# A change to a kernel

A Trainium2 kernel in Tile. Each change is traced through the code before it is run; then its result is given, and at the end why.

## The inputs

From the reference program:

~~~python
D_MODEL = 1024
BATCH = 1
SEQ = 512
DEPTH = 2
N_EVEN = (DEPTH + 1) // 2
N_ODD = DEPTH // 2
D_A = D_MODEL // 2
D_B = D_MODEL // 2
CONV_A = 31
CONV_B = 3
D_IN_EVEN = 2 * D_A + 3 * D_B
D_RNN = D_MODEL
RNN_BLOCK = 256
RNN_HEADS = D_RNN // RNN_BLOCK
CONV_C = 4
LRU_C = 8.0
N_EXPERTS = 16
N_EXPERT_GROUPS = 4
EXPERTS_PER_GROUP = N_EXPERTS // N_EXPERT_GROUPS
TOP_K = 2
D_EXPERT = D_MODEL
MOE_BLOCK = 128
LN_EPS = 1e-5
ALPHA = (2.0 * DEPTH) ** 0.25
BETA = (8.0 * DEPTH) ** -0.25
kernel_name = "hybrid_conformer_shortconv_rglru_grouped_moe_deepnorm"
_drawn_inputs = setup_inputs
def setup_inputs(seed: int = 0) -> dict:
    key = jax.random.key(seed)
    ks = jax.random.split(key, 26)
    nrm = lambda k, shape, s: jax.random.normal(k, shape, jnp.float32) * s
    a0 = jax.random.uniform(ks[19], (N_ODD, D_RNN), jnp.float32, 0.9, 0.999)
    s0 = a0 ** (1.0 / LRU_C)
    lam = jnp.log(s0) - jnp.log1p(-s0)
    return {
        "x": nrm(ks[0], (BATCH, SEQ, D_MODEL), 1.0),
        "ln1_g": 1.0 + nrm(ks[1], (DEPTH, D_MODEL), 0.02),
        "ln1_b": nrm(ks[2], (DEPTH, D_MODEL), 0.02),
        "ln2_g": 1.0 + nrm(ks[3], (DEPTH, D_MODEL), 0.02),
        "ln2_b": nrm(ks[4], (DEPTH, D_MODEL), 0.02),
        "even_w_in": nrm(ks[5], (N_EVEN, D_MODEL, D_IN_EVEN), D_MODEL ** -0.5),
        "even_a_dw": nrm(ks[6], (N_EVEN, CONV_A, D_A), CONV_A ** -0.5),
        "even_a_dw_b": nrm(ks[7], (N_EVEN, D_A), 0.02),
        "even_a_ln_g": 1.0 + nrm(ks[8], (N_EVEN, D_A), 0.02),
        "even_a_ln_b": nrm(ks[9], (N_EVEN, D_A), 0.02),
        "even_b_dw": nrm(ks[10], (N_EVEN, CONV_B, D_B), CONV_B ** -0.5),
        "even_w_out": nrm(ks[11], (N_EVEN, D_A + D_B, D_MODEL), BETA * (D_A + D_B) ** -0.5),
        "odd_w_in": nrm(ks[12], (N_ODD, D_MODEL, 2 * D_RNN), D_MODEL ** -0.5),
        "odd_c_dw": nrm(ks[13], (N_ODD, CONV_C, D_RNN), CONV_C ** -0.5),
        "odd_c_dw_b": nrm(ks[14], (N_ODD, D_RNN), 0.02),
        "odd_w_gate_a": nrm(ks[15], (N_ODD, RNN_HEADS, RNN_BLOCK, RNN_BLOCK), RNN_BLOCK ** -0.5),
        "odd_b_gate_a": nrm(ks[16], (N_ODD, RNN_HEADS, RNN_BLOCK), 0.02),
        "odd_w_gate_x": nrm(ks[17], (N_ODD, RNN_HEADS, RNN_BLOCK, RNN_BLOCK), RNN_BLOCK ** -0.5),
        "odd_b_gate_x": nrm(ks[18], (N_ODD, RNN_HEADS, RNN_BLOCK), 0.02),
        "odd_lam": lam,
        "odd_w_out": nrm(ks[20], (N_ODD, D_RNN, D_MODEL), BETA * D_RNN ** -0.5),
        "w_router": nrm(ks[21], (D_MODEL, N_EXPERTS), D_MODEL ** -0.5),
        "b_router": nrm(ks[22], (N_EXPERTS,), 0.01),
        "moe_w1": nrm(ks[23], (DEPTH, N_EXPERTS, D_MODEL, D_EXPERT), D_MODEL ** -0.5),
        "moe_w3": nrm(ks[24], (DEPTH, N_EXPERTS, D_MODEL, D_EXPERT), D_MODEL ** -0.5),
        "moe_w2": nrm(ks[25], (DEPTH, N_EXPERTS, D_EXPERT, D_MODEL), BETA * D_EXPERT ** -0.5),
    }
def setup_inputs(seed=0):
    import zlib
    import numpy as np
    out = dict(_drawn_inputs(seed))
    spreads = {}
    factors = {'even_a_ln_g': 3.03, 'even_a_ln_b': 4.335, 'odd_b_gate_a': 32.962, 'odd_b_gate_x': 8.0}
    for name, (base, spread) in spreads.items():
        noise = np.random.default_rng([zlib.crc32(name.encode()), seed]).standard_normal(out[name].shape)
        drawn = base * np.exp(spread * noise) if base else spread * noise
        out[name] = __import__('jax').numpy.asarray(drawn.astype(out[name].dtype))
    for name, factor in factors.items():
        out[name] = (out[name] * factor).astype(out[name].dtype)
    return out
~~~

## The kernel

This version passes the check below. Parts that the changes do not touch are left out, as marked.

~~~python
import math
from collections import deque
from contextlib import ExitStack
import concourse.bass as bass
import concourse.tile as tile
from concourse import mybir
from concourse.bass import ds
from concourse.masks import make_identity
from concourse._compat import with_exitstack
F32 = mybir.dt.float32
F32R = mybir.dt.float32r
BF = mybir.dt.bfloat16
I32 = mybir.dt.int32
AF = mybir.ActivationFunctionType
OP = mybir.AluOpType
AX = mybir.AxisListType
P = 128
T = 512
NT = T // P
D = 1024
KD = D // P
HALF = 512
E = 16
NG = 4
EPG = E // NG
EPS = 1e-5
ALPHA = 4.0 ** 0.25
LRU_C = 8.0
NV = 42
NW = 12
def pt(ap, p=P):
    return ap.rearrange("(k p) n -> p k n", p=p)
class Stream:
    def __init__(self, k, cap):
        self.k, self.cap = k, cap
        self.queue, self.live, self.ready = deque(), deque(), deque()
        self.lead = 0
        self.low(k.nc.vector)
    def plan(self, n, src):
        self.queue.append((n, src))
    def plan_cols(self, w, c):
        self.plan(KD, pt(w)[:, :, c * P:(c + 1) * P])
    def plan_rows(self, w, k):
        self.plan(1, pt(w)[:, k:k + 1])
    def plan_expert(self, w1, w3, w2):
        for h in range(2):
            for k in range(0, KD, 2):
                for w in (w1, w3):
                    self.plan(2, pt(w)[:, k:k + 2, h * HALF:(h + 1) * HALF])
        for k in range(KD):
            self.plan_rows(w2, k)
    def pump(self, cap=None):
        while self.queue and len(self.live) < (self.cap if cap is None else cap):
            n, src = self.queue.popleft()
            raw = self.k.V([P, n, D // n], F32, "raw")
            self.k.nc.sync.dma_start(raw, src)
            self.live.append((n, raw))
    def split(self):
        if not self.live:
            self.pump(1)
        n, raw = self.live.popleft()
        wh = self.k.V([P, n, D // n], F32R, "wh")
        wl = self.k.V([P, n, D // n], F32R, "wl")
        self.k.nc.scalar.activation(wh, raw, AF.Copy)
        self.lo[0].tensor_tensor(wl, raw, wh.bitcast(F32), op=OP.subtract)
        self.lo.rotate(-1)
        self.pump()
        return wh, wl
    def low(self, *engines):
        self.lo = deque(engines)
    def get(self):
        w = self.ready.popleft() if self.ready else self.split()
        self.ahead()
        return w
    def ahead(self):
        while len(self.ready) < self.lead and (self.live or self.queue):
            self.ready.append(self.split())
class Trunk:
    def __init__(self, ctx, tc, I, out, dbg=None):
        self.tc, self.nc, self.I, self.out = tc, tc.nc, I, out
        self.dbg = dbg or {}
        self.cp = ctx.enter_context(tc.tile_pool(name="consts", bufs=1))
        self.vp = ctx.enter_context(tc.tile_pool(name="vp", bufs=NV))
        self.wp = ctx.enter_context(tc.tile_pool(name="wp", bufs=NW))
        self.sp = ctx.enter_context(tc.tile_pool(name="small", bufs=3))
        self.pp = ctx.enter_context(tc.tile_pool(name="psum", bufs=8, space=bass.MemoryType.PSUM))
        self.n = 0
        self.kept = None
        self.ws = Stream(self, 4)
    def nm(self, s):
        self.n += 1
        return f"{s}{self.n}"
    def take(self, pool, shape, dt, s, tag):
        if self.kept is None:
            return pool.tile(list(shape), dt, name=self.nm(s), tag=tag)
        key = (tag, s, tuple(shape))
        if key not in self.kept:
            self.kept[key] = pool.tile(list(shape), dt, name=self.nm(s), tag=tag)
        return self.kept[key]
    def V(self, shape, dt=F32, s="v"):
        return self.take(self.vp, shape, dt, s, "v")
    def W(self, shape, dt=F32, s="w"):
        return self.take(self.wp, shape, dt, s, "w")
    def bank(self, shape=(P, HALF), s="b"):
        return self.take(self.pp, shape, F32, s, "b")
    def C(self, shape, dt=F32, s="c"):
        n = self.nm(s)
        return self.cp.tile(shape, dt, name=n, tag=n)
    def S(self, shape, dt=F32, s="s", bufs=3):
        return self.sp.tile(shape, dt, name=self.nm(s), tag=s, bufs=bufs)
    def hilo(self, hi, lo, src, act=True):
        if act:
            self.nc.scalar.activation(hi, src, AF.Copy)
        else:
            self.nc.vector.tensor_copy(hi, src)
        self.nc.vector.tensor_tensor(lo, src, hi.bitcast(F32), op=OP.subtract)
    def identity(self):
        self.ident = self.C([P, P])
        make_identity(self.nc, self.ident)
        t = self.C([P, 1])
        self.nc.scalar.activation(t, self.ident[:, 0:1], AF.Sigmoid)
    def consts(self):
        nc = self.nc
        self.identr = self.C([P, P], F32R)
        nc.vector.tensor_copy(self.identr, self.ident)
        self.ones = self.C([P, P], BF)
        nc.vector.memset(self.ones, 1.0)
        self.tri = self.C([P, P], BF)
        nc.gpsimd.affine_select(out=self.tri, in_=self.ones, pattern=[[1, P]], compare_op=OP.is_gt,
                                fill=0.0, base=0, channel_multiplier=-1)
        it = self.C([P, P], F32)
        nc.gpsimd.iota(it, pattern=[[1, P]], base=0, channel_multiplier=0,
                       allow_small_or_imprecise_dtypes=True)
        self.iota = self.C([P, P], BF)
        nc.vector.tensor_scalar(self.iota, it, 1.0, None, op0=OP.add)
        ip = self.C([P, 1], F32)
        nc.gpsimd.iota(ip, pattern=[[0, 1]], base=0, channel_multiplier=1,
                       allow_small_or_imprecise_dtypes=True)
        self.dum = self.C([P, 2], F32)
        nc.vector.tensor_scalar(self.dum[:, 0:1], ip, float(T), None, op0=OP.add)
        nc.vector.tensor_scalar(self.dum[:, 1:2], self.dum[:, 0:1], -1.0, None, op0=OP.mult)
        self.desc = self.C([P, E], F32)
        nc.vector.tensor_scalar(self.desc, it[:, 0:E], -1.0, float(E), op0=OP.mult, op1=OP.add)
        self.aux = self.C([P, NT, E, 6], BF)
        for t in range(NT):
            nc.gpsimd.memset(self.aux[:, t, :, 0:1], float(t * P))
        nc.vector.tensor_copy(self.aux[:, :, :, 1:2].rearrange("p t e o -> p (t e o)"),
                              ip[:, 0:1].broadcast_to([P, NT * E]))
        nc.gpsimd.memset(self.aux[:, :, :, 2:3], 1.0)
        self.mhalf = self.C([P, 8], F32)
        nc.vector.memset(self.mhalf, -0.5)
        self.wr = self.C([P, KD, E], F32)
        nc.scalar.dma_start(self.wr, pt(self.I["w_router"]))
        self.br = self.C([1, E], F32)
        br = self.I["b_router"]
        nc.scalar.dma_start(self.br, bass.AP(tensor=br.tensor, offset=br.offset, ap=[[0, 1], [1, E]]))
        self.one = self.C([1, P], F32)
        nc.vector.memset(self.one, 1.0)
    def param_rows(self, rows, width, q):
        src = self.V([P, 1024], F32, "prow")
        self.nc.vector.memset(src[:, 0:width], 0.0)
        o = 0
        for r in rows:
            q.dma_start(src[o:o + r.shape[0], 0:width], r)
            o += r.shape[0]
        return src, width, o
    def channel_params(self, src, width, n, res):
        nc = self.nc
        for c0 in range(0, width // P, 4):
            ps = self.bank([P, 4, P], "pp")
            for c in range(4):
                nc.tensor.transpose(ps[:, c], src[:, (c0 + c) * P:(c0 + c + 1) * P], self.ident)
            nc.vector.tensor_copy(res[:, c0:c0 + 4, :], ps[:, :, 0:n])
    def bcast_rows(self, vec, s):
        t = self.V([P, D], F32, s)
        self.nc.scalar.dma_start(t, bass.AP(tensor=vec.tensor, offset=vec.offset, ap=[[0, P], [1, D]]))
        return t
    def stats(self, parts):
        st = self.S([P, 2, 6], F32, "bst")
        for h, q in enumerate(parts):
            self.nc.vector.bn_stats(st[:, h], q)
        return self.moments(st[:, 0:len(parts)])
    def moments(self, st):
        nc = self.nc
        mv = self.S([P, 5], F32, "mv", bufs=4)
        nc.vector.bn_aggr(mv[:, 0:2], st)
        nc.vector.tensor_scalar(mv[:, 2:3], mv[:, 1:2], EPS, None, op0=OP.add)
        nc.gpsimd.tensor_tensor(mv[:, 3:4], mv[:, 2:3], self.mhalf[:, 0:1], op=OP.pow)
        return mv
    def halves(self, z, n=HALF):
        return [z[:, h * n:(h + 1) * n] for h in range(2)]
    def turn_half(self, xs):
        res = []
        for b in range(KD // 2):
            ps = self.bank([P, 2, 2 * P], "xp")
            for j in range(2):
                for t, x in enumerate(xs):
                    self.nc.tensor.transpose(ps[:, j, t * P:(t + 1) * P],
                                             x[:, (2 * b + j) * P:(2 * b + j + 1) * P], self.ident)
            res.append(ps)
        return res
    def scaled(self, ps, b, gb, on_act):
        nc = self.nc
        v = self.W([P, 2, 2 * P], F32, "xv")
        for j in range(2):
            g = gb[:, 2 * b + j]
            if on_act:
                nc.scalar.activation(v[:, j], ps[:, j], AF.Identity, bias=g[:, 1:2], scale=g[:, 0:1])
            else:
                nc.vector.tensor_scalar(v[:, j], ps[:, j], g[:, 0:1], g[:, 1:2], op0=OP.mult, op1=OP.add)
        return v
    def split_half(self, xT, src, b, half):
        c = slice(half * 2 * P, (half + 1) * 2 * P)
        if b not in xT:
            xT[b] = [self.V([P, 2, T], F32R, "xT") for _ in range(2)]
        hi, lo = xT[b]
        self.hilo(hi[:, :, c], lo[:, :, c], src)
    def pairs_in(self, xT):
        return [(xT[k // 2][0][:, k % 2], xT[k // 2][1][:, k % 2]) for k in range(KD)]
    def mm3(self, ps, pairs):
        nc = self.nc
        n = len(pairs)
        for i, ((ah, al), (bh, bl)) in enumerate(pairs):
            nc.tensor.matmul(ps, ah, bh, start=(i == 0), stop=False)
            nc.tensor.matmul(ps, ah, bl, start=False, stop=False)
        for i, ((ah, al), (bh, bl)) in enumerate(pairs):
            nc.tensor.matmul(ps, al, bh, start=False, stop=(i == n - 1))
    def project_in(self, xT, w):
        wh, wl = w
        ps = self.bank()
        self.mm3(ps, [((wh[:, k], wl[:, k]), xT[k]) for k in range(KD)])
        return ps
    def out_begin(self, korder):
        self.wo, self.wo_left, self.po = {}, list(korder), {}
    def out_weights(self, n):
        for _ in range(min(n, len(self.wo_left))):
            self.wo[self.wo_left.pop(0)] = self.ws.get()
    def out_part(self, t, ks, mix, first, last):
        nc = self.nc
        if first:
            self.po[t] = [self.bank(), self.bank()]
        for i, k in enumerate(ks):
            while k not in self.wo:
                self.out_weights(1)
            mh, ml = mix(k, t)
            wh, wl = self.wo[k]
            for a, w in ((mh, wh), (ml, wh), (mh, wl)):
                for h in range(2):
                    nc.tensor.matmul(self.po[t][h], a, w[:, 0, h * HALF:(h + 1) * HALF],
                                     start=(first and i == 0 and a is mh and w is wh),
                                     stop=(last and i == len(ks) - 1 and w is wl))
    def out_finish(self, t, x, g, b):
        v = self.nc.vector
        z = self.V([P, D], F32, "z")
        zh = self.halves(z)
        st = self.S([P, 2, 6], F32, "bst")
        for h, ps in enumerate(self.po.pop(t)):
            v.scalar_tensor_tensor(zh[h], self.halves(x)[h], ALPHA, ps, op0=OP.mult, op1=OP.add)
            v.bn_stats(st[:, h], zh[h])
        mv = self.moments(st)
        for q, gh, bh in zip(zh, self.halves(g), self.halves(b)):
            v.scalar_tensor_tensor(q, q, mv[:, 0:1], gh, op0=OP.subtract, op1=OP.mult)
            v.scalar_tensor_tensor(q, q, mv[:, 3:4], bh, op0=OP.mult, op1=OP.add)
        return z
    def plan_even(self):
        self.order0 = []
        for i in range(4):
            self.order0 += [i, 4 + i]
        for i in range(4):
            self.order0 += [12 + i, 16 + i, 8 + i]
        ks = self.korder(0)
        for idx, c in enumerate(self.order0):
            self.ws.plan_cols(self.I["even_w_in"][0], c)
            if idx >= 12:
                self.ws.plan_rows(self.I["even_w_out"][0], ks.pop(0))
    def korder(self, layer):
        return list(range(KD)) if layer else [4, 5, 6, 7, 0, 1, 2, 3]
    def conv_mixer(self, xT, prm, hook):
        nc, ws = self.nc, self.ws
        W_A, B_A, W_B = 0, 31, 34
# ... lines 281 to 283 left out
        def conv_v(i, av):
            acc = self.bank(s="cv")
            nc.scalar.activation(acc, av, AF.Identity, bias=prm[:, i, B_A:B_A + 1],
                                 scale=prm[:, i, W_A + 30:W_A + 31])
            o = acc
            for s in list(range(2, 31)) + [1]:
                if s == 1:
                    o = self.conv[i] = self.W([P, T], F32, "cacc")
                    nc.vector.tensor_copy(o[:, 0:1], acc[:, 0:1])
                nc.vector.scalar_tensor_tensor(o[:, s:], av[:, 0:T - s], prm[:, i, 30 - s:31 - s],
                                               acc[:, s:], op0=OP.mult, op1=OP.add)
                yield
        def conv_g(i, av):
            acc = self.W([P, T], F32, "cacc")
            nc.scalar.activation(acc, av, AF.Identity, bias=prm[:, i, B_A:B_A + 1],
                                 scale=prm[:, i, W_A + 30:W_A + 31])
            self.conv[i] = acc
            for s in range(1, 31):
                tmp = self.W([P, T], F32, "ctmp")
                nc.scalar.activation(tmp[:, 0:T - s], av[:, 0:T - s], AF.Copy, scale=prm[:, i, 30 - s:31 - s])
                nc.gpsimd.tensor_tensor(acc[:, s:], acc[:, s:], tmp[:, 0:T - s], op=OP.add)
                yield
        def taps(n):
            while n > 0 and (active or todo):
                while todo and len(active) < 2:
                    active.append(todo.popleft())
                g = active.pop(0)
                try:
                    next(g)
                    active.append(g)
                    n -= 1
                except StopIteration:
                    pass
# ... lines 317 to 362 left out
    def even_out(self, prm, xs, g, b):
        nc = self.nc
        G_A, BE_A = 32, 33
        nt, am = {}, {}
        def norm(t):
            ps = self.bank()
            for i in range(4):
                nc.tensor.transpose(ps[:, i * P:(i + 1) * P], self.conv[i][:, t * P:(t + 1) * P], self.ident)
            mv = self.stats([ps])
            nt[t] = self.W([P, HALF], F32, "nt")
            nc.vector.tensor_scalar(nt[t], ps, mv[:, 0:1], mv[:, 3:4], op0=OP.subtract, op1=OP.mult)
        def back(t):
            ps = self.bank([P, 4, P])
            for i in range(4):
                nc.tensor.transpose(ps[:, i], nt[t][:, i * P:(i + 1) * P], self.ident)
            sl = self.W([P, 4, P], F32, "sl")
            for i in range(4):
                nc.scalar.activation(sl[:, i], ps[:, i], AF.Silu,
                                     bias=prm[:, i, BE_A:BE_A + 1], scale=prm[:, i, G_A:G_A + 1])
            am[t] = self.V([P, 2, 4, P], F32R, "mixa")
            self.hilo(am[t][:, 0], am[t][:, 1], sl)
        def mix(k, t):
            if k < 4:
                return am[t][:, 0, k], am[t][:, 1, k]
            return tuple(self.mixb[k][:, j, t * P:(t + 1) * P] for j in range(2))
        A, B = [0, 1, 2, 3], [4, 5, 6, 7]
        x1 = {}
        def finish(t):
            x1[t] = self.out_finish(t, xs.pop(0), g, b)
# ... lines 392 to 410 left out
        ws.cap = 9
        ws.pump()
        self.out_part(3, B, mix, True, False)
        self.router_tile(1, x1.pop(1))
# ... lines 415 to 417 left out
        ws.cap = 11
        ws.lead = 4
        ws.ahead()
        ws.low(nc.vector)
# ... lines 422 to 424 left out
        I, ws = self.I, self.ws
# ... lines 426 to 460 left out
    def rglru_mixer(self, xT, prm, hook):
        nc, ws, v, lsc = self.nc, self.ws, self.nc.vector, self.lsc
        W_C, B_C, B_GA, B_GX = 0, 4, 5, 6
# ... lines 464 to 480 left out
        def finish(c):
            y = ys.pop(c)
            v.tensor_tensor(y, y, hs.pop(c), op=OP.mult)
            m = self.V([P, 2, T], F32R, "mixo")
            self.hilo(m[:, 0], m[:, 1], y, False)
            self.mixo[c] = m
# ... lines 487 to 502 left out
        def gates(h):
            tp, t1 = [], []
            for i in range(2):
                j = 2 * h + i
                got = []
                for w, bias in ((wg[h // 2][0], B_GA), (wg[h // 2][1], B_GX)):
                    wh, wl = w
                    c0, k0 = i * P, 2 * (h % 2)
                    ps = self.bank()
                    self.mm3(ps, [((wh[:, k0 + q, c0:c0 + P], wl[:, k0 + q, c0:c0 + P]), xch[2 * h + q])
                                  for q in range(2)])
                    s = self.W([P, T], F32, "gt")
# ... lines 515 to 558 left out
    def out_end(self, t, x, g, b):
        ws = self.ws
        ws.cap = 16
        ws.pump()
        self.router_tile(t, self.out_finish(t, x, g, b), True)
        ws.cap = 24
        ws.pump()
        ws.lead = 2
    def odd_out(self, xs, g, b):
        def mix(k, t):
            return tuple(self.mixo[k][:, j, t * P:(t + 1) * P] for j in range(2))
# ... lines 570 to 572 left out
        for t in range(NT):
# ... lines 574 to 576 left out
            if t:
                ws.cap = 5 + 2 * t
                ws.pump()
            if t == NT - 1:
                ws.low(nc.gpsimd, nc.vector)
                ws.lead = 4
                ws.ahead()
                ws.low(nc.vector)
# ... lines 585 to 588 left out
    def router_begin(self):
        self.lg = self.bank([P, NT, E], "lg")
        self.x1d = self.tc.dram_tile([T + P, D], F32, name=self.nm("x1d"))
        self.acc = self.tc.dram_tile([T + P, D], F32, name=self.nm("acc"))
# ... lines 593 to 615 left out
    def route(self):
        nc, v = self.nc, self.nc.vector
        G4 = NT * NG
        def s(w, dt=F32):
            return self.S([P, G4, w], dt, f"rt{w}{'b' if dt == BF else ''}", bufs={4: 8, 1: 10}.get(w, 3))
        def b(ap, n):
            return ap.broadcast_to([P, ap.shape[1], n])
        def tg(ap):
            return ap.rearrange("p (t g) o -> p t (g o)", g=NG)
# ... lines 625 to 702 left out
    def slots(self, cols, between=None):
        nc, v = self.nc, self.nc.vector
        n = len(cols)
        ps = self.bank([P, n, 6], "sl")
        ii = self.S([P, 4], I32, "ii", bufs=8)
        u = self.S([P, 4], F32, "su", bufs=3)
        sg = self.S([P, 4], F32, "sg", bufs=8)
        res = [(ii[:, i:i + 1], sg[:, i:i + 1]) for i in range(n)]
        mid = 6 if between is None else 3
        for i, (pos, aux) in enumerate(cols):
            S = self.W([P, NT, P], BF, "S")
            for t in range(NT):
                v.tensor_scalar(S[:, t], self.iota, pos[:, t:t + 1], None, op0=OP.is_equal)
            for t in range(NT):
                nc.tensor.matmul(ps[:, i, 0:mid], S[:, t], aux(t)[:, 0:mid], start=(t == 0), stop=(t == NT - 1))
        v.tensor_scalar(u[:, 0:n], ps[:, :, 2], self.dum[:, 1:2], self.dum[:, 0:1], op0=OP.mult, op1=OP.add)
        v.tensor_tensor(u[:, 0:n], u[:, 0:n], ps[:, :, 0], op=OP.add)
        v.tensor_tensor(ii[:, 0:n], u[:, 0:n], ps[:, :, 1], op=OP.add)
        if between is not None:
            between(res)
            ps = self.bank([P, n, 6], "sl")
            for t in range(NT):
                nc.tensor.matmul(ps[:, 0, mid:], S[:, t], aux(t)[:, mid:], start=(t == 0), stop=(t == NT - 1))
        v.tensor_reduce(sg[:, 0:n], ps[:, :, 3:6], axis=AX.X, op=OP.add)
        return res
    def gather(self, slot):
        xe = self.V([P, D], F32, "xe")
        self.nc.gpsimd.indirect_dma_start(
            out=xe, out_offset=None, in_=self.x1d[:, :],
            in_offset=bass.IndirectOffsetOnAxis(ap=slot[0], axis=0))
        return xe
    def expert_in(self, xe):
        nc = self.nc
        th = self.V([P, KD, P], F32R, "xeh")
        tl = self.V([P, KD, P], F32R, "xel")
        for h in range(2):
            ps = self.bank([P, 4, P])
            for i in range(4):
                k = 4 * h + i
                nc.tensor.transpose(ps[:, i], xe[:, k * P:(k + 1) * P], self.ident)
            self.hilo(th[:, 4 * h:4 * h + 4], tl[:, 4 * h:4 * h + 4], ps)
        return th, tl
    def mm_unit(self, pss, stat, w, first, last):
        nc = self.nc
        wh, wl = w
        n = len(stat)
        for a, q, end in ((0, wh, False), (1, wh, False), (0, wl, True)):
            for i in range(n):
                for j, ps in enumerate(pss):
                    nc.tensor.matmul(ps, stat[i][a], q[:, i, j * HALF:(j + 1) * HALF],
                                     start=(first and i == 0 and a == 0 and not end),
                                     stop=(last and i == n - 1 and end))
    def expert(self, xeT, get, hook):
        nc = self.nc
        th, tl = xeT
        xs = [(th[:, k], tl[:, k]) for k in range(KD)]
        hts, hm = {}, {}
        def hidden(h, p1, p3):
            s = self.W([P, HALF], F32, f"hs{h}")
            nc.scalar.activation(s, p1, AF.Silu)
            nc.vector.tensor_tensor(s, s, p3, op=OP.mult)
            hm[h] = s
        def turn(h):
            ps = self.bank([P, 4, P])
            for i in range(4):
                nc.tensor.transpose(ps[:, i], hm[h][:, i * P:(i + 1) * P], self.ident)
            m = self.V([P, 2, 4, P], F32R, f"ht{h}")
            self.hilo(m[:, 0], m[:, 1], ps)
            for i in range(4):
                hts[4 * h + i] = (m[:, 0, i], m[:, 1, i])
        for u in range(24):
            w = get()
            if u < 16:
                h, k, which = u // 8, u % 8 // 2 * 2, u % 2
                if u % 8 == 0:
                    p13 = [self.bank(s="p1"), self.bank(s="p3")]
                self.mm_unit([p13[which]], xs[k:k + 2], w, k == 0, k == KD - 2)
                if u % 8 == 7:
                    hidden(h, *p13)
            else:
                if u == 16:
                    ys = [self.bank(s="y0"), self.bank(s="y1")]
                self.mm_unit(ys, [hts[u - 16]], w, u == 16, u == 23)
            if u == 11:
                turn(0)
            if u == 17:
                turn(1)
            hook(u)
        return ys
    def scatter(self, ys, slot):
        nc = self.nc
        y = self.V([P, D], F32, "y")
        for h in range(2):
            nc.scalar.activation(y[:, h * HALF:(h + 1) * HALF], ys[h], AF.Identity, scale=slot[1])
        nc.gpsimd.indirect_dma_start(
            out=self.acc[:, :], out_offset=bass.IndirectOffsetOnAxis(ap=slot[0], axis=0),
            in_=y, in_offset=None, compute_op=OP.add)
    def moe(self, layer):
        nc, tc = self.nc, self.tc
        slots, nxt = {}, {}
        def fill(es, between=None):
            for e, s in zip(es, self.slots([(self.pos[:, :, e], lambda t, e=e: self.aux[:, t, e])
                                            for e in es], between)):
                slots[e] = s
        def first(res):
            nxt["xe"] = self.gather(res[0])
            self.gates_out()
        fill([0], first)
        self.extra_blocks()
        fill([1, 2, 3])
        nxt[0] = self.expert_in(nxt.pop("xe"))
        self.ws.cap = 30
        self.ws.pump()
        for e in range(E):
            if e == E - 1:
                with tc.If(self.nextra > 0):
                    it = self.S([P, 1], F32, "it", bufs=1)
                    nc.vector.memset(it, 0.0)
                    self.kept = {}
                    with tc.For_i(0, self.nextra, 1):
                        self.extra(layer, it)
                    self.kept = None
            def hook(u):
                if u == 0 and e + 1 < E:
                    nxt["xe"] = self.gather(slots[e + 1])
                if u == 4 and e % 4 == 1 and e + 3 < E:
                    fill(list(range(e + 3, e + 7)))
                if u == 13 and e + 1 < E:
                    nxt[e + 1] = self.expert_in(nxt.pop("xe"))
                if e == E - 2:
                    if u == 0:
                        self.ws.cap = 8
                    if u == 20:
                        self.place_rows(slots[E - 1][0])
                if e == E - 1:
                    if u == 2:
                        self.base_begin()
                    if 10 <= u < 14:
                        self.base_split(u - 10)
                    if u == 21:
                        self.ws.lead = 0
            ys = self.expert(nxt.pop(e), self.ws.get, hook)
            if e < E - 1:
                self.scatter(ys, slots.pop(e))
        yh = self.V([P, 2, HALF], F32R, "yh")
        yl = self.V([P, 2, HALF], F32R, "yl")
        gate = slots[E - 1][1]
        for t in range(NT - 1):
            self.base_mm(t)
        for h in range(2):
            nc.scalar.activation(yh[:, h], ys[h], AF.Copy, scale=gate)
            nc.vector.scalar_tensor_tensor(yl[:, h], ys[h], gate, yh[:, h].bitcast(F32),
                                           op0=OP.mult, op1=OP.subtract)
        self.yhl = (yh, yl)
    def place_rows(self, tok):
        nc = self.nc
        it = self.W([P, T], F32, "it")
        nc.gpsimd.iota(it, pattern=[[1, T]], base=0, channel_multiplier=0, allow_small_or_imprecise_dtypes=True)
        self.place = self.W([P, T], F32R, "place")
        tf = self.S([P, 1], F32, "tok", bufs=1)
        nc.vector.tensor_copy(tf, tok)
        nc.vector.tensor_scalar(self.place, it, tf, None, op0=OP.is_equal)
    def base_begin(self):
        nc = self.nc
        self.bz, self.bs, self.bp = [], {}, {}
        for t in range(NT):
            z = self.V([P, D], F32, "az")
            nc.gpsimd.dma_start(z, self.acc[t * P:(t + 1) * P])
            self.bz.append(z)
    def base_split(self, t):
        z = self.bz[t]
        h, l = self.V([P, D], F32R, "azh"), self.V([P, D], F32R, "azl")
        self.hilo(h, l, z)
        self.bs[t] = (h, l)
        self.bz[t] = None
    def base_mm(self, t):
        self.bp[t] = [self.bank(), self.bank()]
        for h, ps in enumerate(self.bp[t]):
            for i, q in enumerate(self.bs[t]):
                self.nc.tensor.matmul(ps, self.identr, q[:, h * HALF:(h + 1) * HALF], start=(i == 0), stop=False)
    def total(self, t):
        if t not in self.bp:
            self.base_mm(t)
        pss = self.bp.pop(t)
        for i, q in enumerate(self.yhl):
            for h, ps in enumerate(pss):
                self.nc.tensor.matmul(ps, self.place[:, t * P:(t + 1) * P], q[:, h], start=False, stop=(i == 1))
        return pss
    def extra(self, layer, it):
        nc, v, I = self.nc, self.nc.vector, self.I
        f = self.S([P, 4, E], F32, "xf", bufs=1)
        g = self.S([P, 4], F32, "xg", bufs=1)
        v.tensor_scalar(f[:, 0], self.cum, it, None, op0=OP.is_le)
        v.tensor_reduce(g[:, 0:1], f[:, 0], axis=AX.X, op=OP.add)
        v.tensor_tensor(f[:, 0], f[:, 0], self.cum, op=OP.mult)
        v.tensor_reduce(g[:, 1:2], f[:, 0], axis=AX.X, op=OP.max)
        v.tensor_tensor(g[:, 2:3], g[:, 1:2], it, op=OP.subtract)
        v.tensor_scalar(g[:, 2:3], g[:, 2:3], float(P), -float(P), op0=OP.mult, op1=OP.add)
        v.tensor_scalar(it, it, 1.0, None, op0=OP.add)
        ei = self.S([P, 1], I32, "xei", bufs=1)
        v.tensor_copy(ei, g[:, 0:1])
        er = nc.sync.value_load(ei[0:1, 0:1], min_val=0, max_val=E - 1)
        v.tensor_scalar(g[:, 3:4], g[:, 0:1], -1.0, float(E), op0=OP.mult, op1=OP.add)
        v.tensor_scalar(f[:, 1], self.desc, g[:, 3:4], None, op0=OP.is_equal)
        t = self.S([P, NT, E], F32, "xp", bufs=1)
        v.tensor_tensor(t, self.pos, f[:, 1:2].broadcast_to([P, NT, E]), op=OP.mult)
        pos = self.S([P, NT], F32, "xpos", bufs=1)
        v.tensor_reduce(pos, t, axis=AX.X, op=OP.add)
        v.tensor_scalar(pos, pos, g[:, 2:3], None, op0=OP.add)
        ax = self.W([P, NT, 6, E], F32, "xax")
        v.tensor_tensor(ax.rearrange("p t c e -> p (t c) e"),
                        self.auxT(), f[:, 1:2].broadcast_to([P, NT * 6, E]), op=OP.mult)
        af = self.S([P, NT, 6], F32, "xaf", bufs=1)
        v.tensor_reduce(af, ax, axis=AX.X, op=OP.add)
        a6 = self.S([P, NT, 6], BF, "xa6", bufs=1)
        v.tensor_copy(a6, af)
        slot, = self.slots([(pos, lambda t: a6[:, t])])
        xe = self.gather(slot)
        st = Stream(self, 1)
        st.lead = 0
        st.plan_expert(*(I[n][layer][ds(er, 1)].rearrange("o k n -> (o k) n")
                         for n in ("moe_w1", "moe_w3", "moe_w2")))
        self.scatter(self.expert(self.expert_in(xe), st.get, lambda u: None), slot)
    def auxT(self):
        t = self.W([P, NT, 6, E], F32, "xat")
        for i in range(NT):
            self.nc.vector.tensor_copy(t[:, i], self.aux[:, i].rearrange("p e c -> p c e"))
        return t.rearrange("p t c e -> p (t c) e")
@with_exitstack
def build(ctx, tc, I, out, dbg=None, stop=None):
    k = Trunk(ctx, tc, I, out, dbg)
    nc = tc.nc
    ctx.enter_context(tc.manual_schedule())
    ws = k.ws
    k.identity()
    xt = []
    for t in range(NT):
        x = k.V([P, D], F32, "x")
        nc.sync.dma_start(x, I["x"][0][t * P:(t + 1) * P])
        xt.append(x)
    k.plan_even()
    for layer in range(2):
        for e in range(E):
            ws.plan_expert(I["moe_w1"][layer][e], I["moe_w3"][layer][e], I["moe_w2"][layer][e])
        if layer == 0:
            k.plan_odd()
    ws.pump(4)
    rows0 = k.param_rows([I["even_a_dw"][0], I["even_a_dw_b"], I["even_a_ln_g"], I["even_a_ln_b"],
                          I["even_b_dw"][0]], 512, nc.gpsimd)
    rows1 = k.param_rows([I["odd_c_dw"][0], I["odd_c_dw_b"], I["odd_b_gate_a"].rearrange("o h n -> o (h n)"),
                          I["odd_b_gate_x"].rearrange("o h n -> o (h n)"), I["odd_lam"],
                          I["ln2_g"][0:1], I["ln2_b"][0:1]], 1024, nc.gpsimd)
    xT = {}
    for h in range(2):
        for b, ps in enumerate(k.turn_half(xt[2 * h:2 * h + 2])):
            k.split_half(xT, ps, b, h)
    xt = None
    xT = k.pairs_in(xT)
    ws.cap, ws.lead = 4, 2
    prm, prm1 = k.C([P, 4, 37]), k.C([P, KD, 10])
    def hook(idx):
        if idx == 1:
            k.channel_params(*rows0, prm)
        if idx == 2:
            ws.low(nc.gpsimd)
            ws.cap = 8
        if idx == 3:
            k.consts()
            k.router_begin()
        if idx == 5:
            k.channel_params(*rows1, prm1)
            k.lru_scale(prm1[:, :, 7])
        if idx == 12:
            ws.low(nc.gpsimd, nc.vector)
        if idx == 14:
            ws.cap = 6
    k.conv_mixer(xT, prm, hook)
    xT = None
    g1 = k.bcast_rows(I["ln1_g"][0], "g1")
    b1 = k.bcast_rows(I["ln1_b"][0], "b1")
    xs = []
    for t in range(NT):
        x = k.V([P, D], F32, "xr")
        nc.scalar.dma_start(x, I["x"][0][t * P:(t + 1) * P])
        xs.append(x)
    ws.low(nc.vector)
    ws.lead, ws.cap = 0, 5
    k.even_out(prm, xs, g1, b1)
    g1 = b1 = None
    k.route()
    k.moe(0)
    x2d = tc.dram_tile([T, D], F32, name="x2d")
    xT, ns, mvs, turned = {}, [], [], []
    gb = prm1[:, :, 8:10]
    def normalise(t):
        mv, pss = mvs[t]
        nc.vector.scalar_tensor_tensor(mv[:, 4:5], mv[:, 0:1], -1.0, mv[:, 3:4], op0=OP.mult, op1=OP.mult)
        n = k.V([P, D], F32, "n2")
        for q, ps in zip(k.halves(n), pss):
            nc.scalar.activation(q, ps, AF.Identity, bias=mv[:, 4:5], scale=mv[:, 3:4])
        ns.append(n)
    for t in range(NT + 1):
        if t < NT:
            pss = k.total(t)
            if t == 0:
                k.base_mm(NT - 1)
            mvs.append((k.stats(pss), pss))
        if t:
            normalise(t - 1)
    ws.lead = 2
    ws.low(nc.gpsimd)
    ws.ahead()
    for h in range(2):
        turned.append(k.turn_half(ns[2 * h:2 * h + 2]))
    for b in range(KD // 2):
        v1 = k.scaled(turned[1][b], b, gb, False)
        k.split_half(xT, k.scaled(turned[0][b], b, gb, True), b, 0)
        k.split_half(xT, v1, b, 1)
    g2 = k.bcast_rows(I["ln2_g"][0], "g2")
    b2 = k.bcast_rows(I["ln2_b"][0], "b2")
    for t in range(NT):
        nc.gpsimd.tensor_tensor(ns[t], ns[t], g2, op=OP.mult)
        nc.gpsimd.tensor_tensor(ns[t], ns[t], b2, op=OP.add)
        nc.gpsimd.dma_start(x2d[t * P:(t + 1) * P], ns[t])
    ns = mvs = turned = g2 = b2 = None
    xT = k.pairs_in(xT)
    k.router_begin()
    ws.cap = 5
    ws.low(nc.vector)
    late = []
    def hook(item):
        if item == "x3":
            ws.lead = 3
            ws.low(nc.gpsimd, nc.vector)
        if item == "y3":
            ws.lead = 2
        if item == "y4":
            late.append(k.bcast_rows(I["ln1_g"][1], "g1"))
            late.append(k.bcast_rows(I["ln1_b"][1], "b1"))
        if item == "y5":
            for t in range(NT):
                x = k.V([P, D], F32, "xr")
                nc.scalar.dma_start(x, x2d[t * P:(t + 1) * P])
                late.append(x)
    k.rglru_mixer(xT, prm1, hook)
    xT = None
    ws.low(nc.vector)
    ws.lead = 0
    k.odd_out(late[2:], late[0], late[1])
    late.clear()
    k.route()
    k.moe(1)
    g2 = k.bcast_rows(I["ln2_g"][1], "g2")
    b2 = k.bcast_rows(I["ln2_b"][1], "b2")
    for t in range(NT):
        pss = k.total(t)
        mv = k.stats(pss)
        z = k.V([P, D], F32, "z2")
        for h, q in enumerate(k.halves(z)):
            nc.vector.scalar_tensor_tensor(q, pss[h], mv[:, 0:1], k.halves(g2)[h], op0=OP.subtract, op1=OP.mult)
        nc.vector.scalar_tensor_tensor(z, z, mv[:, 3:4], b2, op0=OP.mult, op1=OP.add)
        nc.sync.dma_start(out[0][t * P:(t + 1) * P], z)
_INS = ['x', 'ln1_g', 'ln1_b', 'ln2_g', 'ln2_b', 'even_w_in', 'even_a_dw', 'even_a_dw_b', 'even_a_ln_g',
        'even_a_ln_b', 'even_b_dw', 'even_w_out', 'odd_w_in', 'odd_c_dw', 'odd_c_dw_b', 'odd_w_gate_a',
        'odd_b_gate_a', 'odd_w_gate_x', 'odd_b_gate_x', 'odd_lam', 'odd_w_out', 'w_router', 'b_router',
        'moe_w1', 'moe_w3', 'moe_w2']
_OUT = ((1, 512, 1024), 'float32')
def kernel(**inputs):
    import numpy as _np
    import concourse.bacc as _bacc
    import concourse.tile as _tile
    from concourse import mybir as _mybir
    from concourse.bass_utils import run_bass_kernel_spmd as _run
    nc = _bacc.Bacc("TRN2", target_bir_lowering=False, num_devices=1)
    arrays, aps = {}, {}
    for name in _INS:
        a = _np.ascontiguousarray(inputs[name])
        arrays[f"in_{name}_dram"] = a
        aps[name] = nc.dram_tensor(f"in_{name}_dram", a.shape, _mybir.dt.from_np(a.dtype), kind="ExternalInput").ap()
    shape, dtype = _OUT
    out = nc.dram_tensor("out_0_dram", shape, _mybir.dt.from_np(_np.dtype(dtype)), kind="ExternalOutput").ap()
    with _tile.TileContext(nc) as tc:
        build(tc, aps, out)
    r = _run(nc, [arrays], core_ids=[0])
    return r.results[0]["out_0_dram"]
~~~

## The check

Each version is built for the chip and then run in the instruction-level simulator with its race detector on. The run must end, and the outputs must be finite and agree with the reference within bounds. A version can fail by a data race, a semaphore race, a deadlock, NaN or inf, wrong values, a read of memory that it has not written, or a refusal by the build. The simulator fills memory that was never written with NaN and refuses most reads of bytes that still belong to an earlier tile. Tile gives a tile its slot at its first write; tiles of one tag take their slots in the order in which the code first writes them, while other ready work may be reordered; a deadlock over slots is found when the kernel is built. The race detector takes semaphore waits and drains, with what follows from them, as order. Queue order serves between TensorE's matmuls and transposes, except in the row-tile case below; on another engine it does not order a compute instruction's write after an earlier compute instruction's read, whatever the distance. It also counts as data races, when nothing orders them, two engines on one PSUM bank and 32-partition quadrant, reads included; two matmuls from different row tiles of one tiling mode into one bank and quadrant; and two Pool instructions in which different Q7 cores both read or both write the same 16 partitions, the cores being counted from each operand's start partition. A wait on an engine's compute instruction covers its earlier compute instructions. Most reads of SBUF or PSUM bytes last written under another tensor's name are refused, padding included.

## Change 1, to the kernel above

~~~diff
--- before.py
+++ after.py
@@ -34,7 +34,7 @@
     def __init__(self, k, cap):
         self.k, self.cap = k, cap
         self.queue, self.live, self.ready = deque(), deque(), deque()
-        self.lead = 0
+        self.lead = self.loads = self.splits = 0
         self.low(k.nc.vector)
     def plan(self, n, src):
         self.queue.append((n, src))
@@ -52,15 +52,17 @@
     def pump(self, cap=None):
         while self.queue and len(self.live) < (self.cap if cap is None else cap):
             n, src = self.queue.popleft()
-            raw = self.k.V([P, n, D // n], F32, "raw")
+            raw = self.k.V([P, n, D // n], F32, f"raw{self.loads % 6}")
+            self.loads += 1
             self.k.nc.sync.dma_start(raw, src)
             self.live.append((n, raw))
     def split(self):
         if not self.live:
             self.pump(1)
         n, raw = self.live.popleft()
-        wh = self.k.V([P, n, D // n], F32R, "wh")
-        wl = self.k.V([P, n, D // n], F32R, "wl")
+        wh = self.k.V([P, n, D // n], F32R, f"wh{self.splits % 3}")
+        wl = self.k.V([P, n, D // n], F32R, f"wl{self.splits % 3}")
+        self.splits += 1
         self.k.nc.scalar.activation(wh, raw, AF.Copy)
         self.lo[0].tensor_tensor(wl, raw, wh.bitcast(F32), op=OP.subtract)
         self.lo.rotate(-1)
@@ -918,10 +920,11 @@
         v.tensor_copy(a6, af)
         slot, = self.slots([(pos, lambda t: a6[:, t])])
         xe = self.gather(slot)
-        st = Stream(self, 1)
-        st.lead = 0
+        st = Stream(self, 4)
+        st.lead = 2
         st.plan_expert(*(I[n][layer][ds(er, 1)].rearrange("o k n -> (o k) n")
                          for n in ("moe_w1", "moe_w3", "moe_w2")))
+        st.pump()
         self.scatter(self.expert(self.expert_in(xe), st.get, lambda u: None), slot)
     def auxT(self):
         t = self.W([P, NT, 6, E], F32, "xat")
~~~

### Trace

1. The diff, hunk by hunk.
- `Stream.__init__`: adds the Python counters `loads` and `splits`, both 0 for each stream.
- `pump`: the name `s` of the raw tile becomes `raw0` to `raw5`. The pool is still `vp`, the tag `"v"`, the shape `[P, n, D // n]` F32.
- `split`: the names become `wh0` to `wh2` and `wl0` to `wl2`, same pool, tag and shape, F32R.
- `extra`: the loop's stream gets `cap` 4 instead of 1 and `lead` 2 instead of 0, and `st.pump()` is added before `expert_in`.

2. Does the renaming alter the main stream `ws`? With `self.kept is None`, `take` returns `pool.tile(..., name=self.nm(s), tag=tag)`. Each call gives a fresh tile of tag `"v"`, so only the name string differs. `ws` is not called inside the `If`: `extra` passes `st.get` and an empty hook. The unrolled part of the kernel is unchanged.

3. Inside `For_i`, `self.kept = {}` holds, and `key = (tag, s, tuple(shape))` returns the same tile for the same name and shape. `plan_expert` queues 24 units: units 0 to 15 have n=2, shape [P, 2, 512]; units 16 to 23 have n=1, shape [P, 1, 1024]. Unit j loads into `raw{j % 6}` and splits into `wh{j % 3}`, `wl{j % 3}`. Both shapes reach all six raw names (16 to 21 give 4, 5, 0, 1, 2, 3) and all three split names.

4. Can a raw tile be overwritten before it is split? `st.pump()` issues loads 0 to 3 into raw0 to raw3. The first `get` finds `ready` empty and calls `split`: it pops unit 0, writes `activation(wh, raw, AF.Copy)` and the subtract, then `pump` issues load 4. `ahead` splits units 1 and 2 and loads 5 and 6. Load 6 goes into raw0, whose two readers were traced in split 0. In general load j+4 follows split j and reuses the tile of load j-2, already split. For u=13, split 15 issues load 19 into raw1 of the other shape. Load 22 reuses the tile of load 16, after split 18. The last load, 23, follows split 19. Every overwrite comes after its readers in the trace, and Tile tracks the write-after-read on one tile with semaphores.

5. Can `wh` or `wl` be overwritten before the matmuls read it? At `get` u the stream returns unit u and `ahead` splits unit u+2. For u=0: unit 0 in wh0, splits 1 and 2 into wh1 and wh2. For u=1: unit 1 is returned, split 3 writes wh0, and the `mm_unit` of unit 0 was traced in the previous trip. For u=14: split 16 writes wh1 of shape [P, 1, 1024], a new tile. For u=21: split 23 writes wh2, which held unit 20, consumed at u=20. For u=22 and 23 `live` and `queue` are empty and nothing is split. Units u, u+1, u+2 always have three distinct residues modulo 3, so `w` holds the right weights when `mm_unit` reads it.

6. Are the operands legal and written first? The DMA is a plain F32 copy on `nc.sync` into SBUF, with `er` loaded on `nc.sync` before it. The split uses ScalarE and VectorE on SBUF, since the new stream calls `self.low(k.nc.vector)`. Each kept tile is written whole by its DMA or split before its first read in every trip.

7. How many `"v"` slots does the loop body take? All `V` tiles share `bufs=NV` = 42 slots of one tag. Each kept tile is one tile object that needs its own slot.
- Before: raw, wh, wl in two shapes each = 6; `xe`, `xeh`, `xel`, `ht0`, `ht1`, `y` = 6; total 12.
- After: raw 6 × 2 = 12, wh 3 × 2 = 6, wl 3 × 2 = 6, plus the same 6; total 30.

8. How many `"v"` tiles are held across the `If`? These are written before it and read after it, and instructions inside an `If` are not interleaved with those outside.
- `nxt[15]` = `th`, `tl` from `expert_in` at u=13 of expert 14: 2 tiles.
- `ws.ready`: `ws.lead = 4` in `even_out`, and in `odd_out` `out_end` sets `ws.lead = 2` and the last trip sets 4. That gives 4 pairs = 8 tiles, or 2 pairs = 4 tiles.
- `ws.live`: `self.ws.cap = 30`, lowered to 8 at u=0 of expert 14. Each of the following 23 gets pops one raw, and `pump` refills only below 8: 30 falls to 8 after 22 pops, then the count stays 8. The queue still has expert 15's units, so 8 tiles.
- Total 18 with lead 4, 14 with lead 2.
The left-out lines of `even_out`, `odd_out`, `route` and `extra_blocks` may move `lead`; they are not guessed at. With lead 0 the total would be 10.

9. A check of the count against the passing code: in the steady expert loop 30 raw tiles plus 8 ready plus the working tiles exceed 42. That is resolved by the slot being given at the first write: the late loads simply wait for a free slot, and earlier splits release them. Across the `If` no such release exists, because the readers of the held tiles come after the block. The drop to `cap = 8` just before the `If` fits this: 18 + 12 = 30 slots, within 42.

10. After the change: 18 + 30 = 48, or 14 + 30 = 44, both above 42. Can a slot inside the body be released early? placeholder At u=11 to 13 the peak is at most 6 + 4 raw, 6 split tiles, and 3 others, 19, and at u=15 it is 6 + 2 + 4 + 3 = 15. With 18 held that is 37, which fits. So the outcome depends on the release points.

11. No `"v"` tile of the loop carries data across the back edge: each is written before it is read in the body, and the body is traced once, since `with tc.For_i` calls `extra` once. All these `"v"` tiles are created inside the body. A release depends on the tile's accessors, which all lie in the body. The Trainium skill does not say whether a slot can be reused within a dynamic loop body. The printed code gives one sign: `kept` exists only for the `For_i` region, and its sole effect is to bound the number of distinct tiles there. If releases inside the body were enough, fresh tiles would serve as in the unrolled part. This indicates that each tile of the loop counts for the whole loop, so the sums of step 10's first line apply.

12. Following that: with 18 held, 24 slots are free. The body first writes `xe`, four raws, `xeh`, `xel`, then the rest of shape one: 6 raw + 6 split + 3 = 15. `ht0` and the shape-two tiles continue the count past 24 near u=15 or 16. That write waits for a slot whose release needs either the end of the loop or expert 15, which follows the `If`.

13. Weighing: data flow and ordering close in steps 4 to 6. The one open fault is slot demand of 44 to 48 against 42, met while the kernel is built and reported as a deadlock over slots. It rests on the inference of step 11 and on `lead` staying at 2 or more. The forecast is a deadlock; a pass is the next most likely result.

Verdict before the run: it deadlocks (chance of passing: 40 in 100).

### Result

The version deadlocked.

~~~text
DeadlockException: Deadlock detected!
Tile xe1716_7180 (needed by I-7110, BassTileConditionalBlock from kernel.py::820) is waiting for a slot of tag 'v' of pool 'vp' (bufs=42); only 14 of that tag's slots are held (by raw01613_6732, raw01632_6810, raw11616_6744, raw11699_7096, raw21619_6756, raw31622_6768, raw41625_6780, raw51628_6792, wh11695_7082, wh21697_7092, wl11696_7083, wl21698_7093, xeh1667_6967, xel1668_6968), but this control-flow block can't start until as many are free as its body uses.
If the tiles on a line above must be live at the same time, raise bufs= for their tag or give some of them another tag.
  line 1087, in kernel: with _tile.TileContext(nc) as tc:
~~~

## Trying a fix

Steps 7 and 8 found this shortage: their count of 30 body tiles with the 14 slots listed as held makes 44 against `bufs=42`; the message prints no body count. The conditional block needs the whole 30 at its start. A repair must save at least two slots. Six raw names are two more than `cap` 4 needs, and each costs two tiles.

~~~diff
--- before.py
+++ after.py
@@ -53,5 +53,5 @@
         while self.queue and len(self.live) < (self.cap if cap is None else cap):
             n, src = self.queue.popleft()
-            raw = self.k.V([P, n, D // n], F32, f"raw{self.loads % 6}")
+            raw = self.k.V([P, n, D // n], F32, f"raw{self.loads % 4}")
             self.loads += 1
             self.k.nc.sync.dma_start(raw, src)
~~~

Four raw names in two shapes take 8 slots, so the body takes 26 and the total with 14 held is 40 of 42. Load j+4 reuses the name of load j, whose two readers in split j are traced before that `pump`, so no unread weights are lost. The risk is layer 1: four ready pairs there would make 44, but `out_end` likely leaves `lead` at 2. A pass is expected. Chance of passing: 87 in 100.

The patched version passed the check.

The run confirms that a 26-tile body fits in both layers; the patched version was not run on a chip. The patch cures the fault and keeps `cap` 4 and `lead` 2. It gives up slack: load j+4 now waits for the readers of load j where the two have the same shape; loads 16 to 19 go into the tiles of the other shape. "Steps 7 and 8 found this shortage": they give the counts, step 10 the sum. `wh` and `wl` still take two tiles per name. The forecast's "likely" guesses at left-out lines.

## Why change 1 failed

The rule is in the message: a control-flow block "can't start until as many are free as its body uses". The slots of tiles read after the `If` cannot be freed first.

Inside the loop, `take` gives one tile per name and shape, and each of these counts for the whole block. Before the change one raw, one `wh` and one `wl` name kept the body at 12 tiles, and the sum at 26.

On a chip. The build stops while the instructions are being ordered, so no program exists and nothing reaches a chip.

The trace in hindsight. Steps 7, 8 and 10 decided it: the counts and the sum "14 + 30 = 44" hold. Step 8 left `lead` open behind left-out lines; the two pairs held in the message agree with 2. Step 11 inferred from `kept` that each tile of the loop counts for the whole loop; the message confirms that the whole body counts.

False steps:
- Step 9, "18 + 12 = 30 slots": 14 are held, so 26. Its "8 ready" does not match the message either, which shows two pairs, 4 tiles, at the block.
- Step 10, "With 18 held that is 37" and "the outcome depends on the release points": 14 are held, and early releases inside the body do not help, because the block asks for its slots before it starts.
- Step 12, "with 18 held, 24 slots are free": 28 are free.
- Step 12, "That write waits for a slot": the block does not start at all, and the message names `xe1716_7180`, not a tile written near u=15 or 16.

To carry over. When a change adds tile names or shapes inside a `tc.If` or `For_i` body, count the distinct tiles of each tag in the body, one per name and shape where a cache keys on both. Add the tiles held across the block and compare the sum with `bufs`.
